# A change to a kernel

A Trainium2 kernel in Tile. Each change is traced through the code before it is run; then its result is given, and at the end why.

## The inputs

From the reference program:

~~~python
D_MODEL = 1024
BATCH = 1
SEQ = 1024
DEPTH = 1
N_BRANCH = 4
BRANCH_W = D_MODEL // 2
RW_N = 64
RW_H = BRANCH_W // RW_N
RW_DECAY_RANK = 64
RW_A_RANK = 64
RW_GN_EPS = 64e-5
RW_SHIFT_W = 3 * BRANCH_W + RW_DECAY_RANK + RW_A_RANK
GLA_H = 4
GLA_DV = BRANCH_W // GLA_H
GLA_DK = GLA_DV // 2
GLA_GATE_RANK = 16
GLA_LOGIT_NORM = 16.0
GLA_CHUNK = 32
ML_H = 4
ML_DV = BRANCH_W // ML_H
ML_DQK = ML_DV // 2
ML_CONV = 4
ML_CHUNK = 64
STAB_INIT = -1e30
HG_H = 4
HG_DK = BRANCH_W // HG_H
HG_DV = BRANCH_W // HG_H
HG_CHUNK = 32
NORM_EPS = 1e-6
COL_SIZES = (
    RW_SHIFT_W, BRANCH_W,
    GLA_H * GLA_DK, GLA_H * GLA_DK, BRANCH_W, GLA_GATE_RANK, BRANCH_W,
    2 * ML_H * ML_DQK, BRANCH_W, ML_H, ML_H, BRANCH_W,
    HG_H * HG_DK, HG_H * HG_DK, BRANCH_W, BRANCH_W,
    N_BRANCH * D_MODEL,
)
N_COLS = sum(COL_SIZES)
kernel_name = 'hybrid_rwkv7_gla_mlstm_hgrn2_gated_merge'
_first_inputs = setup_inputs
_narrow_inputs = setup_inputs
~~~

## The kernel

This version passes the check below. Parts that the changes do not touch are left out, as marked.

~~~python
import math
from contextlib import ExitStack
import concourse.bass as bass
import concourse.tile as tile
from concourse import mybir
from concourse._compat import with_exitstack
from concourse.masks import make_identity
F32 = mybir.dt.float32
F32R = mybir.dt.float32r
U32 = mybir.dt.uint32
AF = mybir.ActivationFunctionType
ALU = mybir.AluOpType
AX = mybir.AxisListType
PSUM = bass.MemoryType.PSUM
DRAM = bass.MemoryType.DRAM
P = 128
T = 1024
D = 1024
NH = 2
HT = T // NH
QT = T // 4
KC = D // P
BLK = P * P + P
BW = 512
KAPPA = math.exp(-0.5)
C_RW, C_RWZ = 0, 1664
C_GQ, C_GK, C_GV, C_GC, C_GZ = 2176, 2432, 2688, 3200, 3216
C_MQK, C_MV, C_MI, C_MF, C_MZ = 3728, 4240, 4752, 4756, 4760
C_HQ, C_HF, C_HI, C_HZ = 5272, 5784, 6296, 6808
C_MERGE = 7320
class Hybrid:
    def __init__(self, ctx, tc, ins, out, y_dram):
        self.ctx, self.tc, self.nc = ctx, tc, tc.nc
        self.i, self.out, self.y = ins, out, y_dram
        self.cp = ctx.enter_context(tc.tile_pool(name="const", bufs=1))
        self.wp = ctx.enter_context(tc.tile_pool(name="wts", bufs=2))
        self.ps = ctx.enter_context(tc.tile_pool(name="psum", bufs=1, space=PSUM))
        self.up = ctx.enter_context(tc.tile_pool(name="upool", bufs=1))
        self.n = 0
        self.dr = ctx.enter_context(tc.tile_pool(name="dram", bufs=1, space=DRAM))
    def nm(self, s):
        self.n += 1
        return f"{s}_{self.n}"
    def bank(self, tag, bufs, cols=512):
        return self.ps.tile([P, cols], F32, tag=tag, bufs=bufs, name=self.nm(tag))
    def pj(self):
        return self.bank("pj", 2)
    def iv(self):
        return self.bank("iv", 2)
    def sc(self):
        return self.bank("sc", 2)
    def yw(self):
        return self.bank("yw", 2)
    def h(self, s="h", cols=260):
        return self.wk.tile([P, cols], F32, tag=f"h{cols}", bufs=self.bufs[f"h{cols}"], name=self.nm(s))
    def e(self, s):
        return self.wk.tile([P, HT], F32, tag="e", bufs=self.bufs["e"], name=self.nm(s))
    def hin(self, s, tag="in"):
        return self.wk.tile([P, HT], F32, tag=tag, bufs=self.bufs[tag], name=self.nm(s))
    def pcol(self, name, i=0):
        o = self.prow[name] + i
        return self.PT[:, o : o + 1]
    def consts(self):
        nc, cp = self.nc, self.cp
        self.ident = cp.tile([P, P], F32, name="ident")
        make_identity(nc, self.ident[:])
        i = self.i
        rows = [
            ("c", i["c"], 8), ("norm_g", i["norm_g"], 8), ("ada_b", i["ada_b"], 24),
            ("mu", i["rw_mu"], 13), ("w0", i["rw_w0"], 4), ("a0", i["rw_a0"], 4),
            ("k_k", i["rw_k_k"], 4), ("k_a", i["rw_k_a"], 4), ("r_k", i["rw_r_k"], 4),
            ("ln_g", i["rw_ln_g"], 4), ("ln_b", i["rw_ln_b"], 4), ("gk_b", i["gla_gk_b"], 2),
            ("gla_g", i["gla_norm_g"], 4), ("ml_g", i["ml_norm_g"], 4), ("hg_g", i["hg_norm_g"], 4),
            ("lb", i["hg_lb_logits"], 4), ("conv", i["ml_conv_w"], 16),
        ]
        pr = cp.tile([P, P], F32, name="prow")
        nc.gpsimd.memset(pr[:], 0.0)
        self.prow, o = {}, 0
        for name, ap, n in rows:
            self.prow[name] = o
            if name == "conv":
                src = ap[0].rearrange("k (n p) -> (k n) p", p=P)
            else:
                src = ap.rearrange("a (n p) -> (a n) p", p=P)
            nc.gpsimd.dma_start(pr[o : o + n, :], src)
            o += n
        ps = self.iv()
        nc.tensor.transpose(ps[:, :P], pr[:], self.ident[:])
        self.PT = cp.tile([P, P], F32, name="PT")
        nc.vector.tensor_copy(self.PT[:], ps[:, :P])
        self.bo2 = cp.tile([P, 2], F32, name="bo2")
        nc.gpsimd.memset(self.bo2[:], 0.0)
        nc.gpsimd.memset(self.bo2[0:64, 0:1], 1.0)
        nc.gpsimd.memset(self.bo2[64:128, 1:2], 1.0)
        self.nhalf = cp.tile([P, 8], F32, name="nhalf")
        nc.vector.memset(self.nhalf[:], -0.5)
        PT, pr_ = self.PT, self.prow
        self.DV = cp.tile([P, 72], F32, name="DV")
        self.dv, o = {}, 0
        for name, src, n, s, b in (
            ("omm", "mu", 13, -1.0, 1.0), ("hw0", "w0", 4, 0.5, 0.0), ("ha0", "a0", 4, 0.5, 0.0),
            ("hka", "k_a", 4, 0.5, 0.0), ("omhka", "k_a", 4, -0.5, 1.0), ("hlg", "ln_g", 4, 0.25, 0.0),
            ("hlb", "ln_b", 4, 0.25, 0.0), ("hgla", "gla_g", 4, 0.25, 0.0), ("hml", "ml_g", 4, 0.25, 0.0),
            ("hhg", "hg_g", 4, 0.25, 0.0), ("conv", "conv", 16, 1.0, 0.0),
        ):
            q = pr_[src]
            nc.vector.tensor_scalar(self.DV[:, o : o + n], PT[:, q : q + n], s, b, ALU.mult, ALU.add)
            self.dv[name] = o
            if name == "conv":
                for tap in range(4):
                    v = self.DV[:, o + 4 * tap + 2 : o + 4 * tap + 4]
                    nc.vector.tensor_scalar_mul(v, v, 1.0 / 32)
            o += n
    def dcol(self, name, i=0):
        o = self.dv[name] + i
        return self.DV[:, o : o + 1]
    def make_u(self, first):
        nc, i = self.nc, self.i
        self.uh = [self.up.tile([P, KC, HT], F32R, name=f"uh{h}") for h in range(NH)]
        self.ul = [self.up.tile([P, KC, HT], F32R, name=f"ul{h}") for h in range(NH)]
        self.ada = self.cp.tile([P, 24], F32, name="ada")
        self.cond = self.cp.tile([P, 8], F32, name="cond")
        self.one = self.cp.tile([P, 1], F32, name="one")
        nc.vector.memset(self.one[:], 1.0)
        with self.tc.tile_pool(name="setup", bufs=1) as sp:
            xt = []
            for t in range(8):
                x = sp.tile([P, D], F32, name=f"x{t}")
                nc.sync.dma_start(x[:], i["x"][0, t * P : (t + 1) * P, :])
                xt.append(x)
            self.consts()
            aw = []
            for j in range(KC):
                w = sp.tile([P, KC, 2, P], F32, tag="adaw", bufs=4, name=f"adaw{j}")
                for s in range(2):
                    c0 = s * D + j * P
                    nc.sync.dma_start(w[:, :, s, :], i["ada_w"][0, :, c0 : c0 + P].rearrange("(k p) c -> p k c", p=P))
                aw.append(w)
                if j == 1:
                    ws = [self.wload([(0, self.win(c0))]) for c0 in first]
            ss = sp.tile([P, 8], F32, name="ss")
            rs = sp.tile([P, 8], F32, name="rs")
            xT = [sp.tile([P, HT], F32, name=f"xT{j}") for j in range(2 * KC)]
            for h in range(NH):
                for t in range(4 * h, 4 * h + 4):
                    sq = sp.tile([P, D], F32, tag="sq", bufs=2, name=f"sq{t}")
                    nc.scalar.activation(sq[:], xt[t][:], AF.Square, accum_out=ss[:, t : t + 1])
                    nc.gpsimd.tensor_scalar(rs[:, t : t + 1], ss[:, t : t + 1], 1.0 / D, 1e-6, ALU.mult, ALU.add)
                    nc.gpsimd.tensor_tensor(rs[:, t : t + 1], rs[:, t : t + 1], self.nhalf[:, 0:1], ALU.pow)
                    nc.vector.tensor_scalar_mul(xt[t][:], xt[t][:], rs[:, t : t + 1])
                for k in range(KC):
                    ps = self.iv()
                    for t in range(4):
                        nc.tensor.transpose(ps[:, t * P : (t + 1) * P], xt[4 * h + t][:, k * P : (k + 1) * P], self.ident[:])
                    nc.scalar.copy(xT[2 * k + h][:], ps[:])
            c = self.prow["c"]
            th = sp.tile([P, 8], F32, name="cth")
            hc = sp.tile([P, 8], F32, name="hc")
            nc.scalar.activation(th[:], self.PT[:, c : c + 8], AF.Tanh, scale=0.5)
            nc.vector.tensor_scalar_mul(hc[:], self.PT[:, c : c + 8], 0.5)
            nc.vector.scalar_tensor_tensor(self.cond[:], th[:], 1.0, hc[:], ALU.add, ALU.mult)
            b, g = self.prow["ada_b"], self.prow["norm_g"]
            sD = sp.tile([P, 8], F32, name="sD")
            aps = self.sc()
            pss = [[self.pj() for h in range(NH)], [self.yw() for h in range(NH)]][: len(first)]
            for j in range(KC):
                acc = sp.tile([P, 2, P], F32, tag="adacc", bufs=2, name=f"adacc{j}")
                for k in range(KC):
                    w = aw[j][:, k]
                    if k == 0:
                        nc.vector.tensor_scalar(acc[:], w, self.cond[:, k : k + 1], None, ALU.mult)
                    else:
                        nc.vector.scalar_tensor_tensor(acc[:], w, self.cond[:, k : k + 1], acc[:], ALU.mult, ALU.add)
                for s in range(2):
                    nc.tensor.matmul(aps[:, 8 * s + j : 8 * s + j + 1], lhsT=acc[:, s, :], rhs=self.one[:], start=True, stop=True)
                nc.vector.tensor_tensor(self.ada[:, j : 9 + j : 8], aps[:, j : 9 + j : 8], self.PT[:, b + j : b + 9 + j : 8], ALU.add)
                nc.vector.scalar_tensor_tensor(sD[:, j : j + 1], self.ada[:, 8 + j : 9 + j], 1.0, self.PT[:, g + j : g + j + 1], ALU.add, ALU.mult)
                for h in range(NH):
                    x, u = xT[2 * j + h], sp.tile([P, HT], F32, tag="u", bufs=3, name=f"u{j}{h}")
                    ab = dict(scale=sD[:, j : j + 1], bias=self.ada[:, j : j + 1])
                    nc.scalar.activation(u[:], x[:], AF.Identity, **ab)
                    nc.scalar.copy(self.uh[h][:, j, :], u[:])
                    nc.gpsimd.tensor_tensor(self.ul[h][:, j, :], u[:], self.uh[h][:, j, :].bitcast(F32), ALU.subtract)
                for (hi, lo), pp in zip(ws, pss):
                    for h in range(NH):
                        xh, xl = self.uh[h][:, j, :], self.ul[h][:, j, :]
                        nc.tensor.matmul(pp[h][:], lhsT=hi[:, j, :], rhs=xh, start=j == 0, stop=False)
                        nc.tensor.matmul(pp[h][:], lhsT=lo[:, j, :], rhs=xh, start=False, stop=False)
                        nc.tensor.matmul(pp[h][:], lhsT=hi[:, j, :], rhs=xl, start=False, stop=j == KC - 1)
        return pss
    def gate_col(self, j):
        nc = self.nc
        w = self.wp.tile([P, KC, P], F32, tag="wraw", bufs=1, name=self.nm("gw"))
        c0 = 2 * D + j * P
        nc.sync.dma_start(w[:], self.i["ada_w"][0, :, c0 : c0 + P].rearrange("(k p) c -> p k c", p=P))
        nc.gpsimd.tensor_tensor(w[:], w[:], self.cond[:].unsqueeze(2).broadcast_to([P, KC, P]), ALU.mult)
        a = self.sm.tile([P, P], F32, tag="gacc", bufs=1, name=self.nm("gacc"))
        nc.vector.reduce_sum(a[:], w[:].rearrange("p k c -> p c k"), axis=AX.X)
        ps = self.iv()
        nc.tensor.matmul(ps[:, 0:1], lhsT=a[:], rhs=self.one[:], start=True, stop=True)
        b = self.prow["ada_b"] + 16 + j
        nc.vector.tensor_tensor(self.ada[:, 16 + j : 17 + j], ps[:, 0:1], self.PT[:, b : b + 1], ALU.add)
    def wload(self, pieces, width=P, nk=KC):
        nc = self.nc
        raw = self.wp.tile([P, KC, P], F32, tag="wraw", bufs=1, name=self.nm("wraw"))
        lo = self.wp.tile([P, KC, P], F32R, tag="wlo", bufs=2, name=self.nm("wlo"))
        hi = self.wp.tile([P, KC, P], F32R, tag="whi", bufs=2, name=self.nm("whi"))
        if sum(p[1].shape[1] for p in pieces) < width:
            nc.gpsimd.memset(raw[:, :, :width], 0.0)
        for o, ap in pieces:
            nc.sync.dma_start(raw[:, :nk, o : o + ap.shape[1]], ap.rearrange("(k p) c -> p k c", p=P))
        nc.scalar.copy(hi[:, :nk, :width], raw[:, :nk, :width])
        nc.vector.tensor_tensor(lo[:, :nk, :width], raw[:, :nk, :width], hi[:, :nk, :width].bitcast(F32), ALU.subtract)
        return hi, lo
    def win(self, c0, n=P):
        return self.i["w_in"][0, :, c0 : c0 + n]
    def mm3(self, ps, hi, lo, xh, xl, nk, width=P):
        nc = self.nc
        for k in range(nk):
            a, b = hi[:, k, :width], lo[:, k, :width]
            nc.tensor.matmul(ps[:width, :], lhsT=a, rhs=xh[:, k, :], start=k == 0, stop=False)
            nc.tensor.matmul(ps[:width, :], lhsT=a, rhs=xl[:, k, :], start=False, stop=False)
            nc.tensor.matmul(ps[:width, :], lhsT=b, rhs=xh[:, k, :], start=False, stop=k == nk - 1)
    def project(self, c0, evac, pieces=None, width=P):
        hi, lo = self.wload(pieces or [(0, self.win(c0))], width)
        for h in range(NH):
            ps = self.pj()
            self.mm3(ps, hi, lo, self.uh[h], self.ul[h], KC, width)
            evac(h, ps)
    def silu2(self, src, name, scale=1.0, tag="in"):
        src = src[:, :HT]
        th = self.e("th")
        self.nc.scalar.activation(th[:], src, AF.Tanh, scale=0.5 / scale)
        o = self.hin(name, tag)
        self.nc.vector.scalar_tensor_tensor(o[:], th[:], 1.0, src, ALU.add, ALU.mult)
        return o
    def emit_y(self, m, q, ct, y):
        self.nc.sync.dma_start(self.y[m, q // 2, :, ct, (q % 2) * QT : (q % 2 + 1) * QT], y[:, :QT])
    def a_consts(self):
        nc, cp = self.nc, self.cp
        z = lambda n, shape: cp.tile(shape, F32, name=n)
# ... lines 242 to 250 left out
        for c in range(4):
            for r in range(2):
                for q in range(2):
                    strict = (q == 1) if c % 2 == 0 else (q == 0)
                    v = self.msk[64 * r : 64 * r + 64, c, 64 * q : 64 * q + 64]
                    nc.gpsimd.affine_select(out=v, in_=v, pattern=[[1, 64]], compare_op=ALU.is_ge, fill=0.0,
                                            base=-1 if strict else 0, channel_multiplier=-1)
        self.pmR = {}
        for s in (16, 32):
# ... lines 260 to 270 left out
        self.nd = [self.dr.tile([4, BLK], F32, name=f"nd{b}") for b in range(2)]
        self.xd = [self.dr.tile([8, BLK], F32, name=f"xd{b}") for b in range(2)]
# ... lines 273 to 283 left out
    def pair_mask(self, m, s, right_cols=False):
        nc = self.nc
        nb = 64 // s
        v = m[:].rearrange("p (b t) -> p b t", t=s)
        nc.gpsimd.memset(m[:], 1.0)
        lo = 0 if right_cols else s
        nc.gpsimd.affine_select(out=v, in_=v, pattern=[[-2 * s, nb], [0, s]], compare_op=ALU.is_ge, fill=0.0,
                                base=-lo, channel_multiplier=1)
        nc.gpsimd.affine_select(out=v, in_=v, pattern=[[2 * s, nb], [0, s]], compare_op=ALU.is_ge, fill=0.0,
                                base=lo + s - 1, channel_multiplier=-1)
    def shift_mix(self, ps, col, prev, half, o):
        nc = self.nc
        mu = self.pcol("mu", col)
        nc.scalar.activation(o[:], ps[:], AF.Copy, scale=self.dcol("omm", col))
        if half == 1:
            nc.vector.scalar_tensor_tensor(o[:, 0:1], prev[0][:], mu, o[:, 0:1], ALU.mult, ALU.add)
        else:
            prev[0] = self.sm.tile([P, 1], F32, tag="prev", bufs=6, name=self.nm("prev"))
            nc.vector.tensor_copy(prev[0][:], ps[:, HT - 1 : HT])
        nc.vector.scalar_tensor_tensor(o[:, 1:HT], ps[:, 0 : HT - 1], mu, o[:, 1:HT], ALU.mult, ALU.add)
    def a_code(self):
        nc = self.nc
        self.code, prev = [], [None]
        def ev(h, ps):
            t = self.cp.tile([P, HT], F32, name=f"code{h}")
            self.shift_mix(ps, 12, prev, h, t)
            nc.scalar.activation(t[0:64, :], t[0:64, :], AF.Tanh)
            self.code.append(t)
        for h in range(NH):
            ev(h, self.first[0][h])
    def a_proj(self, p):
        res = self.ast[p] = {}
        for nme, c0, col in (("r", C_RW + p * P, p), ("k", C_RW + 512 + p * P, 4 + p), ("v", C_RW + 1024 + p * P, 8 + p)):
            prev = [None]
            def ev(h, ps, nme=nme, col=col, prev=prev):
                o = res[nme, h] = self.hin(nme)
                self.shift_mix(ps, col, prev, h, o)
            if p == 0 and nme == "r":
                for h in range(NH):
                    ev(h, self.first[1][h])
            else:
                self.project(c0, ev)
    def a_all(self):
        st = self.ast
        items = [(p, q) for p in range(4) for q in range(4)]
        N = len(items)
        self.a_proj(0)
        S = [self.a_front(*items[0])]
        self.a_solve(S[0])
        S.append(self.a_front(*items[1]))
        gi = 0
        for n, (p, q) in enumerate(items):
            self.a_double(S[n])
            gi = self.a_chain(q, S[n], self.Gbd[p % 2], 0 if q == 0 else gi)
            if n + 1 < N:
                self.a_solve(S[n + 1])
            if n + 2 < N:
                S.append(self.a_front(*items[n + 2]))
            if q == 0:
                self.project(C_RWZ + p * P, lambda h, ps: st[p].__setitem__(("z", h), self.silu2(ps, "sz", tag="zz")))
            self.a_out(p, q, S[n], st[p]["z", q // 2])
            S[n] = None
            if q == 1 and p < 3:
                self.a_proj(p + 1)
            self.gates(GA[n])
            self.tails()
    def a_front(self, p, q):
        nc = self.nc
        r, k, v = (self.ast[p][n, q // 2][:, self.qsl(q)] for n in "rkv")
        c4 = lambda t, n=64: t.rearrange("p (c t) -> p c t", t=n)
        S_ = {}
        code = self.code[q // 2][:, (q % 2) * QT : (q % 2 + 1) * QT]
        sq = self.h("sq")
        nc.scalar.activation(sq[:, :QT], k, AF.Square, scale=self.pcol("k_k", p))
        pss = self.iv()
        for t in range(2):
            nc.tensor.matmul(pss[:, 2 * t : 2 * t + 2], lhsT=sq[:, t * P : (t + 1) * P], rhs=self.bo2[:], start=True, stop=True)
        rn = self.sm.tile([P, 4], F32, tag="rn", bufs=3, name=self.nm("rn"))
        nc.vector.tensor_scalar_max(rn[:], pss[:, 0:4], 1e-24)
        nc.gpsimd.tensor_tensor(rn[:], rn[:], self.nhalf[:, 0:4], ALU.pow)
        rb = self.h("rb")
        nc.vector.tensor_copy(c4(rb[:, :QT]), rn[:].unsqueeze(2).broadcast_to([P, 4, 64]))
        pw = self.iv()
        nc.tensor.matmul(pw[:, 0:QT], lhsT=self.wau[0:64, p * P : (p + 1) * P], rhs=code[0:64, :], start=True, stop=True)
        th = self.h("th")
# ... lines 369 to 373 left out
        S = self.h("S")
# ... lines 375 to 382 left out
        fa = self.sm.tile([P, 8], F32, tag="fa", bufs=4, name=self.nm("fa"))
# ... lines 384 to 387 left out
        S_["f"] = fa
        pa = self.iv()
        nc.tensor.matmul(pa[:, 0:QT], lhsT=self.wau[64:128, p * P : (p + 1) * P], rhs=code[64:128, :], start=True, stop=True)
        ta = self.h("ta")
# ... lines 392 to 396 left out
        VW = self.wk.tile([P, 2, 2, P], F32, tag="VW", bufs=self.bufs["VW"], name=self.nm("VW"))
        pv = self.iv()
        for t in range(2):
            nc.tensor.transpose(pv[:, t * P : (t + 1) * P], v[:, t * P : (t + 1) * P], self.ident[:])
        pv4 = pv[:, 0:QT].rearrange("p (c t) -> p c t", t=P)
        nc.scalar.copy(VW[0:64, :, 0, :], pv4[0:64, :, :])
        nc.scalar.copy(VW[64:128, :, 1, :], pv4[64:128, :, :])
        S_["VW"] = VW
        prn = self.iv()
        for t in range(2):
            nc.tensor.transpose(prn[:, t * P : (t + 1) * P], rb[:, t * P : (t + 1) * P], self.ident[:])
        kk = self.h("kk")
        nc.vector.scalar_tensor_tensor(kk[:, :QT], k, self.pcol("k_k", p), prn[:, 0:QT], ALU.mult, ALU.mult)
        AR = self.wk.tile([P, 2, 4, 64], F32, tag="AR", bufs=self.bufs["AR"], name=self.nm("AR"))
        KB = self.wk.tile([P, 2, 4, 64], F32, tag="KB", bufs=self.bufs["KB"], name=self.nm("KB"))
        q4 = lambda a: a.rearrange("p (c q) t -> p c q t", q=2)
        f4 = lambda t: t.rearrange("p (c q t) -> p c q t", q=2, t=64)
        nc.vector.scalar_tensor_tensor(AR[:, :, 1:3, :], f4(kk[:, :QT]), -1.0, q4(c4(E1[:], 65)[:, :, 0:64]), ALU.mult, ALU.mult)
        nc.vector.tensor_tensor(AR[:, :, 0:4:3, :], f4(r), q4(c4(E1[:], 65)[:, :, 1:65]), ALU.mult)
# ... lines 416 to 421 left out
        nc.vector.scalar_tensor_tensor(rk[:, :QT], r, self.pcol("r_k", p), kp[:, :QT], ALU.mult, ALU.mult)
        pb = self.iv()
        nc.tensor.matmul(pb[:, 0:QT], lhsT=self.boh[:], rhs=rk[:, :QT], start=True, stop=True)
        bv = self.wk.tile([P, QT], F32, tag="bv", bufs=self.bufs["bv"], name=self.nm("bv"))
        nc.vector.tensor_tensor(bv[:], v, pb[:, 0:QT], ALU.mult)
        S_["bv"] = bv
        SB = self.wk.tile([P, 4, 2, 192], F32, tag="SB", bufs=self.bufs["SB"], name=self.nm("SB"))
# ... lines 429 to 431 left out
        S_["ARf"] = ARf
        pt = self.iv()
        for j in range(4):
            nc.tensor.transpose(pt[:, j * P : (j + 1) * P], KBf[:, j * P : (j + 1) * P], self.ident[:])
        nc.scalar.copy(SB[:, :, :, 128:192], pt[:].rearrange("p (c h t) -> p c h t", h=2, t=64))
        for h in range(2):
# ... lines 438 to 444 left out
    def a_solve(self, st):
        nc = self.nc
        SB = st["SB"]
        NT, xr = self.NT[self.grp % 2], self.xr[self.grp % 2]
        nd, xd = self.nd[self.grp % 2], self.xd[self.grp % 2]
        XY = self.wk.tile([P, 2, 4, P], F32, tag="XY", bufs=self.bufs["XY"], name=self.nm("XY"))
# ... lines 451 to 454 left out
        nc.scalar.copy(NT4[64:128, :, :, 64:128], SB[64:128, 0:4:2, :, 64:128])
        blk = lambda t, g0, n: bass.AP(tensor=t.tensor, offset=t.offset + g0 * BLK, ap=[[P, P], [BLK, n], [1, P]])
        diag = lambda t, g0: bass.AP(tensor=t.tensor, offset=t.offset + g0 * BLK, ap=[[16 * P + 16, 32], [P, 16], [1, 16]])
        nc.sync.dma_start(blk(nd[:], 0, 4), NT[:])
        nb = self.wk.tile([32, 256], F32, tag="nb", bufs=2, name=self.nm("nb"))
# ... lines 460 to 462 left out
        for i in range(1, 16):
            tm = self.wk.tile([32, 240], F32, tag="tm", bufs=1, name=self.nm("tm"))
# ... lines 465 to 472 left out
    def a_double(self, st):
        nc = self.nc
        SB = st["SB"]
        X, Y, NT = st["X"], st["Y"], st["NT"]
        half = lambda a, s, z: a.rearrange("p (b q t) -> p b q t", q=2, t=s)[:, :, z, :]
        for s in (16, 32):
            pq = self.sc()
            for i in range(4):
                nc.tensor.matmul(pq[:, i * P : (i + 1) * P], lhsT=NT[:, i, :], rhs=X[:, i, :], start=True, stop=True)
            Q = self.wk.tile([P, 4, P], F32, tag="Q", bufs=self.bufs["Q"], name=self.nm("Q"))
# ... lines 483 to 510 left out
    def a_chain(self, q, st, G, gi):
        nc = self.nc
        SB, VW, ARf, fa = st["SB"], st["VW"], st["ARf"], st["f"]
        if q > 0:
# ... lines 515 to 518 left out
            gi += 1
        else:
            nc.gpsimd.memset(G[gi % 2][0:64, 0:64], 0.0)
            nc.gpsimd.memset(G[gi % 2][64:128, 64:128], 0.0)
        for c in range(4):
# ... lines 524 to 527 left out
            gi += 1
            yw = self.yw()
            mm = lambda o, l, r, **kw: nc.tensor.matmul(o, lhsT=l, rhs=r, skip_group_check=True, **kw)
            mm(yw[:, 0:P], ARf[:, c * P : (c + 1) * P], Gc[:], start=True, stop=False)
            Gf = self.sm.tile([P, 64], F32, tag="Gf", bufs=3, name=self.nm("Gf"))
            for h in range(2):
                hr = slice(64 * h, 64 * h + 64)
                nc.gpsimd.tensor_scalar(Gf[hr, :], Gc[hr, hr], fa[hr, c : c + 1], None, ALU.mult)
                mm(yw[ar, hr], SB[kr, c, h, ar], VW[kr, cp_, par, hr], start=False, stop=False)
            nc.vector.tensor_copy(VW[ar, cp_, par, :], yw[ar, 0:P])
            for h in range(2):
                hr = slice(64 * h, 64 * h + 64)
                mm(yw[hr, 128:192], SB[:, c, h, 128:192], VW[:, cp_, par, hr], start=False, stop=True)
            for h in range(2):
                hr = slice(64 * h, 64 * h + 64)
                mm(yw[kr, hr], SB[:, c, h, kr], VW[:, cp_, par, hr], start=False, stop=True)
            for h in range(2):
                hr = slice(64 * h, 64 * h + 64)
                nc.vector.scalar_tensor_tensor(Gn[hr, hr], yw[hr, 128:192], fa[hr, c : c + 1], Gf[hr, :], ALU.mult, ALU.add)
            nc.scalar.copy(VW[kr, cp_, 0, :], yw[kr, 0:P])
        return gi
    def a_out(self, p, q, st, sz):
        nc = self.nc
        y4 = st["VW"][:, :, 0, :].rearrange("p c (h t) -> p c h t", t=64)
        b4 = lambda a: a.rearrange("p (c h) -> p c h", h=2)
        f4 = lambda a: a[:, :QT].rearrange("p (c h t) -> p c h t", h=2, t=64)
        ms = self.sm.tile([P, 8], F32, tag="ms", bufs=3, name=self.nm("ms"))
        nc.vector.reduce_sum(b4(ms[:, 0:4]), y4, axis=AX.X)
        nc.gpsimd.tensor_scalar(ms[:, 0:4], ms[:, 0:4], -1.0 / 64, None, ALU.mult)
        d = self.h("d")
        nc.vector.tensor_tensor(f4(d), y4, b4(ms[:, 0:4]).unsqueeze(3).broadcast_to([P, 2, 2, 64]), ALU.add)
# ... lines 559 to 561 left out
        nc.gpsimd.tensor_scalar(ms[:, 4:8], ms[:, 4:8], 1.0 / 64, 64e-5, ALU.mult, ALU.add)
        nc.gpsimd.tensor_tensor(ms[:, 4:8], ms[:, 4:8], self.nhalf[:, 0:4], ALU.pow)
        nc.vector.tensor_tensor(f4(d), f4(d), b4(ms[:, 4:8]).unsqueeze(3).broadcast_to([P, 2, 2, 64]), ALU.mult)
        def tail():
            pt = self.yw()
            for t in range(2):
                nc.tensor.transpose(pt[:, t * P : (t + 1) * P], d[:, t * P : (t + 1) * P], self.ident[:])
            t1 = self.h("t1")
            nc.vector.scalar_tensor_tensor(t1[:, :QT], pt[:, 0:QT], self.dcol("hlg", p), st["bv"][:], ALU.mult, ALU.add)
            y = self.h("y")
            nc.vector.scalar_tensor_tensor(y[:, :QT], t1[:, :QT], self.dcol("hlb", p), sz[:, self.qsl(q)], ALU.add, ALU.mult)
            self.emit_y(0, q, p, y)
        self.late.append(tail)
    LV = (64, 32, 16, 8, 4, 2, 1)
    def g_consts(self):
        nc, cp = self.nc, self.cp
        self.pmL = {}
        for s in self.LV:
            self.pmL[s] = cp.tile([P, 64], F32, name=f"pmL{s}")
            self.pair_mask(self.pmL[s], s, right_cols=True)
        self.mres = {}
        for n in (32, 64, 128):
            m = cp.tile([P, QT], F32, name=f"mres{n}")
# ... lines 585 to 588 left out
        for b in range(2):
            t = cp.tile([P, 2, P], F32, name=f"AT{b}")
            nc.gpsimd.memset(t[:], 0.0)
            self.AT.append(t)
        self.atn = 0
        lb = self.prow["lb"]
        l = self.PT[:, lb : lb + 4]
        e = cp.tile([P, 4], F32, name="lbe")
        nc.vector.tensor_tensor(e[:], l, l, ALU.subtract)
        nc.scalar.activation(e[:], e[:], AF.Exp)
        r = cp.tile([P, 4], F32, name="lbr")
        nc.vector.reciprocal(r[:], e[:])
        nc.vector.tensor_tensor(e[:], e[:], r[:], ALU.mult)
        self.lb = cp.tile([P, 4], F32, name="lbt")
        nc.vector.tensor_tensor(self.lb[:], e[:], e[:], ALU.subtract)
        self.omlb = cp.tile([P, 4], F32, name="omlb")
        nc.vector.tensor_scalar(self.omlb[:], self.lb[:], -1.0, 1.0, ALU.mult, ALU.add)
    def cums(self, lg):
        out = {}
        for n in (32, 64, 128):
            c = self.h(f"c{n}")
            self.nc.vector.tensor_tensor_scan(c[:, :QT], self.mres[n][:], lg, 0.0, ALU.mult, ALU.add)
            out[n] = c
        return out
    def level_factor(self, s, cs, lg, scale):
        nc = self.nc
        sp = lambda t: t[:, :QT].rearrange("p (b z t) -> p b z t", z=2, t=s)
        x = self.h("lx")
        nb = QT // (2 * s)
        if s == 1:
            nc.scalar.activation(sp(x)[:, :, 1, :], sp(lg)[:, :, 1, :], AF.Exp, scale=scale)
            return x
        c = cs[64] if s == 64 else cs[32]
        ref = sp(c)[:, :, 0, s - 1 : s].broadcast_to([P, nb, s])
        e = self.h("le")
        nc.gpsimd.tensor_tensor(sp(e)[:, :, 0, :], ref, sp(c)[:, :, 0, :], ALU.subtract)
        if s >= 32:
            nc.scalar.activation(sp(x)[:, :, 0, :], sp(e)[:, :, 0, :], AF.Exp, scale=scale)
            nc.scalar.activation(sp(x)[:, :, 1, :], sp(c)[:, :, 1, :], AF.Exp, scale=scale)
        else:
            nc.gpsimd.tensor_tensor(sp(e)[:, :, 1, :], sp(c)[:, :, 1, :], ref, ALU.subtract)
            nc.scalar.activation(x[:, :QT], e[:, :QT], AF.Exp, scale=scale)
        return x
    def rms_out(self, m, q, ct, O, sz, g, eps):
        nc = self.nc
        ss = self.sm.tile([P, 2], F32, tag="ss", bufs=4, name=self.nm("ss"))
        O4 = O[:, :QT].rearrange("p (c t) -> p c t", t=P)
        on = self.h("on")
# ... lines 637 to 639 left out
        nc.gpsimd.tensor_scalar(ss[:], ss[:], 1.0 / P, eps, ALU.mult, ALU.add)
        nc.gpsimd.tensor_tensor(ss[:], ss[:], self.nhalf[:, 0:2], ALU.pow)
        nc.vector.tensor_tensor(on4, O4, ss[:].unsqueeze(2).broadcast_to([P, 2, P]), ALU.mult)
        def tail():
            pt = self.yw()
            for t in range(2):
                nc.tensor.transpose(pt[:, t * P : (t + 1) * P], on[:, t * P : (t + 1) * P], self.ident[:])
            y = self.h("y")
            nc.vector.scalar_tensor_tensor(y[:, :QT], pt[:, 0:QT], g, sz, ALU.mult, ALU.mult)
            self.emit_y(m, q, ct, y)
        self.late.append(tail)
    def tails(self):
        for f in self.late:
            f()
        self.late = []
    def silu_ev(self, name, R):
        return lambda h, ps: R.__setitem__((name, h), self.silu2(ps, name))
    def qcopy(self, name, R):
        def ev(h, ps):
            t = self.hin(name)
            self.nc.scalar.copy(t[:], ps[:])
            R[name, h] = t
        return ev
    @staticmethod
    def qsl(q):
        return slice((q % 2) * QT, (q % 2 + 1) * QT)
    def turn(self, src, name, cols=P, dst=None):
        nc = self.nc
        pv = self.iv()
        for t in range(2):
            nc.tensor.transpose(pv[:, t * P : (t + 1) * P], src[:, t * P : (t + 1) * P], self.ident[:])
        if name is None:
            return pv
        o = self.h(name)
        o4 = o[:, : 2 * cols].rearrange("p (c t) -> p c t", t=cols)
        nc.scalar.copy(o4[:, :, 0:P], pv[:, 0:QT].rearrange("p (c t) -> p c t", t=P))
        return o
    def d_unit(self, hd):
        nc = self.nc
        R = {}
        def ev_f(h, ps):
# ... lines 681 to 692 left out
            nc.scalar.activation(k[:], km[:], AF.Exp, scale=-1.0)
            nc.gpsimd.tensor_scalar(k[:], k[:], self.omlb[:, hd : hd + 1], None, ALU.mult)
            R["lg", h], R["k", h] = lg, k
        def quarter(q):
            if q == 0:
                R["S"] = self.sm.tile([P, P], F32, tag="dS", bufs=4, name=self.nm("dS"))
                nc.gpsimd.memset(R["S"][:], 0.0)
            R["S"] = self.d_quarter(hd, q, *(R[n, q // 2][:, self.qsl(q)] for n in ("q", "k", "lg", "v", "z")), R["S"])
        c = lambda c0, ev: (lambda: self.project(c0 + hd * P, ev))
        return [c(C_HF, ev_f), c(C_HQ, self.silu_ev("q", R)), c(C_HI, self.qcopy("v", R)), c(C_HZ, self.silu_ev("z", R))], quarter
    def d_quarter(self, hd, qi, q, k, lg, v, sz, S):
        nc = self.nc
        cs = self.cums(lg)
        c128 = cs[128]
        ch = lambda t: t[:, :QT].rearrange("p (c t) -> p c t", t=P)
        V = self.turn(v, "V")
        last = ch(c128)[:, :, P - 1 : P]
        f = self.sm.tile([P, 2], F32, tag="df", bufs=4, name=self.nm("df"))
# ... lines 711 to 721 left out
        Z = []
        for s in self.LV:
            x = self.level_factor(s, cs, lg, 1.0)
            sp = lambda t: t[:, :QT].rearrange("p (b z t) -> p b z t", z=2, t=s)
            nc.vector.tensor_tensor(sp(x)[:, :, 1, :], sp(x)[:, :, 1, :], sp(q)[:, :, 1, :], ALU.mult)
            if s > 1:
                nc.vector.tensor_tensor(sp(x)[:, :, 0, :], sp(x)[:, :, 0, :], sp(k)[:, :, 0, :], ALU.mult)
            Z.append(x)
        ps_ = self.iv()
        for c in range(2):
            cs_ = slice(c * P, (c + 1) * P)
            nc.tensor.matmul(ps_[:, cs_], lhsT=kT[:, cs_], rhs=V[:, cs_], start=True, stop=True)
        sc2 = [self.sc() for _ in range(2)]
        for li, s in enumerate(self.LV):
            for c in range(2):
                cc = slice(c * P, (c + 1) * P)
                lhs = (k if s == 1 else Z[li])[:, cc]
                rhs = Z[li][:, cc].rearrange("p (b z t) -> p b z t", z=2, t=s)[:, :, 1, :]
                nc.tensor.matmul(sc2[c][:, 64 * li : 64 * li + 64].rearrange("p (b t) -> p b t", t=s), lhsT=lhs, rhs=rhs,
# ... lines 741 to 743 left out
        AT = self.AT[self.atn % 2]
        self.atn += 1
        dq = self.sm.tile([P, 2], F32, tag="dq", bufs=4, name=self.nm("dq"))
# ... lines 747 to 752 left out
        O = self.h("O")
        for c in range(2):
            cc = slice(c * P, (c + 1) * P)
            po = self.yw()
            nc.tensor.matmul(po[:, 0:P], lhsT=AT[:, c, :], rhs=V[:, cc], start=True, stop=False)
            nc.tensor.matmul(po[:, 0:P], lhsT=qe[:, cc], rhs=S[:], start=False, stop=True)
            nc.vector.scalar_tensor_tensor(O[:, cc], V[:, cc], dq[:, c : c + 1], po[:, 0:P], ALU.mult, ALU.add)
            Sn = self.sm.tile([P, P], F32, tag="dS", bufs=4, name=self.nm("dS"))
            nc.vector.scalar_tensor_tensor(Sn[:], S[:], f[:, c : c + 1], ps_[:, cc], ALU.mult, ALU.add)
            S = Sn
        self.rms_out(3, qi, hd, O, sz, self.dcol("hhg", hd), 4e-6)
        return S
    def misc(self):
        nc, cp = self.nc, self.cp
        self.gup = cp.tile([16, 256], F32, name="gup")
        nc.sync.dma_start(self.gup[:], self.i["gla_gk_up"][0])
        bb = cp.tile([P, 1], F32, name="mlb")
# ... lines 770 to 773 left out
        def ev(h, ps):
            g = cp.tile([16, HT], F32, name=f"gcode{h}")
            nc.scalar.copy(g[:], ps[0:16, :])
            self.gcode.append(g)
            ip, lf = self.hin("ip"), self.hin("lf")
            self.ip.append(ip)
            self.lf.append(lf)
            nc.vector.tensor_scalar(ip[0:4, :HT], ps[32:36, :], bb[32:36, :], None, ALU.add)
            x, e = self.e("fx"), self.e("fe")
            nc.vector.tensor_scalar(x[0:4, :HT], ps[64:68, :], bb[64:68, :], None, ALU.add)
            nc.scalar.activation(e[0:4, :HT], x[0:4, :HT], AF.Abs)
            nc.scalar.activation(e[0:4, :HT], e[0:4, :HT], AF.Exp, scale=-1.0)
# ... lines 786 to 788 left out
    def b_consts(self):
        nc, cp = self.nc, self.cp
        self.Sbd = []
        for b in range(2):
            t = cp.tile([P, 2, P], F32, name=f"Sbd{b}")
            nc.gpsimd.memset(t[:], 0.0)
            self.Sbd.append(t)
    def b_unit(self, pr):
        nc = self.nc
        R = {}
        def quarter(q):
            if q == 0:
                for h in range(2):
                    nc.gpsimd.memset(self.Sbd[0][64 * h : 64 * h + 64, h, :], 0.0)
            g = lambda n: R[n, q // 2][:, self.qsl(q)]
            self.b_quarter(pr, q, g("q"), g("k"), [g("v0"), g("v1")], [g("z0"), g("z1")])
        c = lambda c0, ev: (lambda: self.project(c0, ev))
        return [
            c(C_GQ + pr * P, self.qcopy("q", R)), c(C_GK + pr * P, self.qcopy("k", R)),
            c(C_GV + 2 * pr * P, self.qcopy("v0", R)), c(C_GV + (2 * pr + 1) * P, self.qcopy("v1", R)),
            c(C_GZ + 2 * pr * P, self.silu_ev("z0", R)), c(C_GZ + (2 * pr + 1) * P, self.silu_ev("z1", R)),
        ], quarter
    def b_quarter(self, pr, qi, q, k, v, sz):
        nc = self.nc
        ch = lambda t: t[:, :QT].rearrange("p (c t) -> p c t", t=P)
        SC = 1.0 / 16
# ... lines 815 to 826 left out
        V = [self.turn(v[j], "V") for j in range(2)]
        last = ch(c128)[:, :, P - 1 : P]
        f = self.sm.tile([P, 2], F32, tag="df", bufs=4, name=self.nm("df"))
# ... lines 830 to 846 left out
        Z, R = [], []
        for s in self.LV:
# ... lines 849 to 851 left out
            r = self.wk.tile([P, 2, 2, 64], F32, tag="Zr", bufs=self.bufs["Zr"], name=self.nm("Zr"))
# ... lines 853 to 862 left out
        O = [self.h("O") for _ in range(2)]
        for c in range(2):
# ... lines 865 to 871 left out
            AT = self.AT[self.atn % 2]
# ... lines 873 to 878 left out
            dq = self.sm.tile([P, 2], F32, tag="dq", bufs=4, name=self.nm("dq"))
# ... lines 880 to 892 left out
    def c_consts(self):
        nc, cp = self.nc, self.cp
        W = NH * HT
        self.cm = cp.tile([P, 2, P], F32, name="cmask")
# ... lines 897 to 899 left out
        self.sel = cp.tile([4, 4, P], F32, name="sel")
# ... lines 901 to 903 left out
        self.sel2 = cp.tile([4, 4, 64], F32, name="sel2")
# ... lines 905 to 907 left out
        self.ca = cp.tile([4, W], F32, name="ca")
        self.ct = cp.tile([P, 8, 4, 4], F32, name="ctok")
        self.wc = cp.tile([P, 2, 8], F32, name="cwcb")
        wc = cp.tile([4, 8], F32, name="cwc")
# ... lines 912 to 914 left out
        for h in range(NH):
# ... lines 916 to 926 left out
            mp = self.sm.tile([4, 4], F32, tag="cmp", bufs=2, name=self.nm("cmp"))
# ... lines 928 to 945 left out
        for pr in range(2):
# ... lines 947 to 949 left out
    def c_unit(self, pr):
        nc = self.nc
        R = {}
        def conv_ev(name, ct, scale):
            prev = [None]
            def ev(h, ps):
                acc = self.e("cacc")
                w = lambda tap: self.dcol("conv", 4 * tap + ct)
                nc.scalar.activation(acc[:], ps[:], AF.Copy, scale=w(3))
                for d in (1, 2, 3):
                    nc.vector.scalar_tensor_tensor(acc[:, d:HT], ps[:, 0 : HT - d], w(3 - d), acc[:, d:HT], ALU.mult, ALU.add)
                    if h == 1:
                        nc.vector.scalar_tensor_tensor(acc[:, 0:d], prev[0][:, 3 - d : 3], w(3 - d), acc[:, 0:d], ALU.mult, ALU.add)
                if h == 0:
                    prev[0] = self.sm.tile([P, 3], F32, tag="cprev", bufs=3, name=self.nm("cprev"))
                    nc.vector.tensor_copy(prev[0][:], ps[:, HT - 3 : HT])
                R[name, h] = self.silu2(acc, name, scale)
            return ev
        def quarter(q):
            if q == 0:
                R["C"] = self.sm.tile([P, P + 1], F32, tag="cC", bufs=3, name=self.nm("cC"))
                nc.gpsimd.memset(R["C"][:], 0.0)
            g = lambda n: R[n, q // 2][:, self.qsl(q)]
            R["C"] = self.c_quarter(pr, q, g("q"), g("k"), [g("v0"), g("v1")], [g("z0"), g("z1")], R["C"])
# ... lines 974 to 993 left out
    def c_quarter(self, pr, qi, q, k, v, sz, C):
# ... lines 995 to 999 left out
        V = []
# ... lines 1001 to 1015 left out
        SD = []
# ... lines 1017 to 1027 left out
        for c in range(2):
            pc = self.iv()
            Cn = self.sm.tile([P, N1], F32, tag="cC", bufs=3, name=self.nm("cC"))
            for h in range(2):
# ... lines 1032 to 1036 left out
                t = self.sm.tile([P, N1], F32, tag="ctm", bufs=2, name=self.nm("ctm"))
# ... lines 1038 to 1040 left out
            C = Cn
        for h in range(2):
            st = self.sm.tile([P, 8], F32, tag="cst", bufs=4, name=self.nm("cst"))
# ... lines 1044 to 1056 left out
    def gates(self, n):
        nc = self.nc
        for _ in range(n):
            if not self.gl:
                return
            m, d = self.gl.pop(0)
            def ev(h, ps, m=m, d=d):
                g = self.gp.tile([P, HT], F32, tag="g", bufs=2, name=self.nm("g"))
                nc.scalar.activation(g[:], ps[:], AF.Tanh, scale=0.5)
                nc.scalar.dma_start(self.gdr[m, d, :, h, :], g[:])
            self.project(C_MERGE + D * m + d * P, ev)
    def yload(self, m, h):
        nc = self.nc
        t = self.p2.tile([P, 2, 4, HT], F32R, tag="yt", bufs=2, name=self.nm("yt"))
        for c in range(4):
            r = self.p2.tile([P, HT], F32, tag="yr", bufs=3, name=self.nm("yr"))
            nc.sync.dma_start(r[:], self.y[m, h, :, c, :])
            nc.scalar.copy(t[:, 0, c, :], r[:])
            nc.vector.tensor_tensor(t[:, 1, c, :], r[:], t[:, 0, c, :].bitcast(F32), ALU.subtract)
        return t
    def bload(self, m, d):
        nc = self.nc
        f = lambda t: t[:].rearrange("p k c -> p (k c)").rearrange("p (k c) -> p k c", c=2 * P)
        raw = self.wp.tile([P, KC, P], F32, tag="wraw", bufs=1, name=self.nm("wraw"))
        lo = self.wp.tile([P, KC, P], F32R, tag="wlo", bufs=2, name=self.nm("wlo"))
        hi = self.wp.tile([P, KC, P], F32R, tag="whi", bufs=2, name=self.nm("whi"))
        nc.sync.dma_start(f(raw), self.i["w_branch"][0, m, :, d * P : (d + 2) * P].rearrange("(k p) c -> p k c", p=P))
        nc.scalar.copy(hi[:], raw[:])
        nc.vector.tensor_tensor(lo[:], raw[:], hi[:].bitcast(F32), ALU.subtract)
        return f(hi), f(lo)
    def merge(self, order):
        nc = self.nc
        accum = lambda dt: self.p2.tile([P, NH, HT], dt, tag="acc", bufs=9, name=self.nm("acc"))
# ... lines 1090 to 1095 left out
        for mi, m in enumerate(order):
            if mi:
                y = [self.yload(m, h) for h in range(NH)]
            for d in range(KC):
# ... lines 1100 to 1102 left out
                th = self.p2.tile([P, NH, HT], F32, tag="th", bufs=2, name=self.nm("th"))
                nc.scalar.dma_start(th[:], self.gdr[m, d])
                if mi == 3:
                    mhi.append(accum(F32R))
                    mlo.append(self.p2.tile([P, NH, HT], F32R, name=f"mlo{d}"))
                for h in range(NH):
# ... lines 1109 to 1114 left out
                    g = self.p2.tile([P, HT], F32, tag="g", bufs=2, name=self.nm("g"))
# ... lines 1116 to 1126 left out
    def out_consts(self):
        nc, cp = self.nc, self.cp
        pt = self.iv()
        nc.tensor.transpose(pt[0:8, 0:P], self.ada[:, 16:24], self.ident[:])
        gr = cp.tile([8, P], F32, name="grow")
        nc.vector.tensor_copy(gr[:], pt[0:8, 0:P])
        gd = self.dr.tile([1, D], F32, name="gated")
        nc.sync.dma_start(gd[:].rearrange("a (k p) -> (a k) p", p=P), gr[:])
        self.gd = gd
    def wout_piece(self, n, j):
        nc = self.nc
        if j == 0:
            self.wo.append([self.up.tile([P, KC, HT], F32R, tag=f"{t}{n}", name=f"{t}o{n}") for t in ("uh", "ul")])
            self.gate = self.p2.tile([P, HT], F32, tag="gate", name=self.nm("gate"))
# ... lines 1141 to 1144 left out
        for k in range(2):
            r = self.p2.tile([P, HT], F32, tag="yr", bufs=3, name=self.nm("yr"))
# ... lines 1147 to 1152 left out
    def finish(self, mh, ml):
        nc, i, p2, wo = self.nc, self.i, self.p2, self.wo
        rows = [p2.tile([P, 4, D], F32, tag="yt", bufs=2, name=f"rows{j}") for j in range(2)]
        fg = rows[0][:, 1, :]
        nc.scalar.dma_start(fg, i["final_g"].unsqueeze(0).broadcast_to([P, D]))
        for t in range(8):
# ... lines 1159 to 1161 left out
            ss = p2.tile([P, 2], F32, tag="fss", bufs=2, name=self.nm("fss"))
# ... lines 1163 to 1181 left out
def hybrid_trunk_kernel(ctx, tc, x, c, norm_g, ada_w, ada_b, w_in, rw_mu, rw_w0, rw_w_up, rw_a0, rw_a_up, rw_k_k, rw_k_a,
# ... lines 1183 to 1187 left out
    ydr = k.dr.tile([4, NH, P, 4, HT], F32, name="ydram")
    k.y = ydr
    k.gdr = k.dr.tile([4, KC, P, NH, HT], F32, name="gdram")
# ... lines 1191 to 1193 left out
    cp = k.cp
    for units, consts, bufs in PARTS:
        with ExitStack() as c1:
            k.cp = c1.enter_context(tc.tile_pool(name="const1", bufs=1))
            k.wk = c1.enter_context(tc.tile_pool(name="wk", bufs=1))
            k.sm = c1.enter_context(tc.tile_pool(name="sm", bufs=2))
# ... lines 1200 to 1203 left out
    k.cp = cp
    k.p2 = ctx.enter_context(tc.tile_pool(name="p2", bufs=1))
    k.gp = k.p2
    k.finish(*k.merge((0, 1, 2, 3)))
GA = (1, 1, 1, 1) * 4
GB = ((0, 1, 0, 1),) * 4 + ((0, 0, 0, 1),) * 3 + ((1, 1, 1, 1),)
WO = ((0, 4), (0, 6), (1, 0), (1, 2), (1, 4), (1, 6), (2, 0), (2, 2))
PARTS = (
# ... lines 1212 to 1216 left out
_INS = ["x", "c", "norm_g", "ada_w", "ada_b", "w_in", "rw_mu", "rw_w0", "rw_w_up", "rw_a0", "rw_a_up", "rw_k_k", "rw_k_a",
        "rw_r_k", "rw_ln_g", "rw_ln_b", "gla_gk_up", "gla_gk_b", "gla_norm_g", "ml_conv_w", "ml_i_b", "ml_f_b", "ml_norm_g",
        "hg_lb_logits", "hg_norm_g", "w_branch", "w_out", "final_g"]
_OUTS = [((1, 1024, 1024), "float32")]
def kernel(**inputs):
# ... lines 1222 to 1228 left out
    for name in _INS:
        a = _np.ascontiguousarray(inputs[name])
        arrays[f"in_{name}_dram"] = a
        args.append(nc.dram_tensor(f"in_{name}_dram", a.shape, _mybir.dt.from_np(a.dtype), kind="ExternalInput").ap())
    for i, (shape, dtype) in enumerate(_OUTS):
        dt = _mybir.dt.from_np(_np.dtype(dtype))
        args.append(nc.dram_tensor(f"out_{i}_dram", shape, dt, kind="ExternalOutput").ap())
# ... lines 1236 to 1240 left out
~~~

## The check

Each version is built for the chip and then run in the instruction-level simulator with its race detector on. The run must end, and the outputs must be finite and agree with the reference within bounds. A version can fail by a data race, a semaphore race, a deadlock, NaN or inf, wrong values, a read of memory that it has not written, or a refusal by the build. The simulator fills memory that was never written with NaN and refuses most reads of bytes that still belong to an earlier tile. Tile gives a tile its slot at its first write; tiles of one tag take their slots in the order in which the code first writes them, while other ready work may be reordered; a deadlock over slots is found when the kernel is built.

## Change 1, to the kernel above

~~~diff
--- before.py
+++ after.py
@@ -60,7 +60,7 @@
     def pcol(self, name, i=0):
         o = self.prow[name] + i
         return self.PT[:, o : o + 1]
-    def consts(self):
+    def consts(self, sp):
         nc, cp = self.nc, self.cp
         self.ident = cp.tile([P, P], F32, name="ident")
         make_identity(nc, self.ident[:])
@@ -73,27 +73,37 @@
             ("gla_g", i["gla_norm_g"], 4), ("ml_g", i["ml_norm_g"], 4), ("hg_g", i["hg_norm_g"], 4),
             ("lb", i["hg_lb_logits"], 4), ("conv", i["ml_conv_w"], 16),
         ]
-        pr = cp.tile([P, P], F32, name="prow")
-        nc.gpsimd.memset(pr[:], 0.0)
-        self.prow, o = {}, 0
+        self.PT = cp.tile([P, P], F32, name="PT")
+        self.prow, o, self.loads = {}, 0, []
+        pr = None
         for name, ap, n in rows:
+            if name in ("c", "mu"):
+                o0, pr = o, sp.tile([P, P], F32, name=f"prow{o}")
             self.prow[name] = o
             if name == "conv":
                 src = ap[0].rearrange("k (n p) -> (k n) p", p=P)
             else:
                 src = ap.rearrange("a (n p) -> (a n) p", p=P)
-            nc.gpsimd.dma_start(pr[o : o + n, :], src)
+            load = lambda d=pr[o - o0 : o - o0 + n, :], src=src: nc.scalar.dma_start(d, src)
+            load() if o0 == 0 else self.loads.append(load)
             o += n
+            if name == "ada_b":
+                self.pturn(pr, 0, o)
+        self.prest = (pr, o0, o)
+        self.nhalf = cp.tile([P, 8], F32, name="nhalf")
+        nc.vector.memset(self.nhalf[:], -0.5)
+    def pturn(self, pr, o0, o1):
+        n = o1 - o0
         ps = self.iv()
-        nc.tensor.transpose(ps[:, :P], pr[:], self.ident[:])
-        self.PT = cp.tile([P, P], F32, name="PT")
-        nc.vector.tensor_copy(self.PT[:], ps[:, :P])
+        self.nc.tensor.transpose(ps[:, :n], pr[:n, :], self.ident[:n, :n])
+        self.nc.vector.tensor_copy(self.PT[:, o0:o1], ps[:, :n])
+    def consts2(self):
+        nc, cp = self.nc, self.cp
+        self.pturn(*self.prest)
         self.bo2 = cp.tile([P, 2], F32, name="bo2")
         nc.gpsimd.memset(self.bo2[:], 0.0)
         nc.gpsimd.memset(self.bo2[0:64, 0:1], 1.0)
         nc.gpsimd.memset(self.bo2[64:128, 1:2], 1.0)
-        self.nhalf = cp.tile([P, 8], F32, name="nhalf")
-        nc.vector.memset(self.nhalf[:], -0.5)
         PT, pr_ = self.PT, self.prow
         self.DV = cp.tile([P, 72], F32, name="DV")
         self.dv, o = {}, 0
@@ -123,12 +133,12 @@
         self.one = self.cp.tile([P, 1], F32, name="one")
         nc.vector.memset(self.one[:], 1.0)
         with self.tc.tile_pool(name="setup", bufs=1) as sp:
+            self.consts(sp)
             xt = []
             for t in range(8):
                 x = sp.tile([P, D], F32, name=f"x{t}")
                 nc.sync.dma_start(x[:], i["x"][0, t * P : (t + 1) * P, :])
                 xt.append(x)
-            self.consts()
             aw = []
             for j in range(KC):
                 w = sp.tile([P, KC, 2, P], F32, tag="adaw", bufs=4, name=f"adaw{j}")
@@ -153,6 +163,8 @@
                     for t in range(4):
                         nc.tensor.transpose(ps[:, t * P : (t + 1) * P], xt[4 * h + t][:, k * P : (k + 1) * P], self.ident[:])
                     nc.scalar.copy(xT[2 * k + h][:], ps[:])
+                    if self.loads:
+                        self.loads.pop(0)()
             c = self.prow["c"]
             th = sp.tile([P, 8], F32, name="cth")
             hc = sp.tile([P, 8], F32, name="hc")
@@ -181,6 +193,8 @@
                     nc.scalar.activation(u[:], x[:], AF.Identity, **ab)
                     nc.scalar.copy(self.uh[h][:, j, :], u[:])
                     nc.gpsimd.tensor_tensor(self.ul[h][:, j, :], u[:], self.uh[h][:, j, :].bitcast(F32), ALU.subtract)
+                if j == 2:
+                    self.consts2()
                 for (hi, lo), pp in zip(ws, pss):
                     for h in range(NH):
                         xh, xl = self.uh[h][:, j, :], self.ul[h][:, j, :]
~~~

### Trace

1. The diff, hunk by hunk.
 - `consts(self, sp)` now takes the setup pool.
 - The single `prow` tile in `cp`, its memset and its full 128-row transpose go. `PT` is allocated first. Two tiles `prow0` and `prow40` come from `sp`. Loads move from `nc.gpsimd` to `nc.scalar`, and those of the second tile are deferred as lambdas in `self.loads`. `nhalf` stays in `consts`.
 - New `pturn` transposes n rows through an `iv` bank into `PT[:, o0:o1]`. New `consts2` holds the second `pturn`, `bo2` and `DV`.
 - `self.consts(sp)` moves ahead of the x loads.
 - After each xT copy one deferred load is popped.
 - At `j == 2` in the ada loop `consts2` is called.

2. Row offsets by hand. c is at 0 (8 rows), norm_g at 8 (8), ada_b at 16 (24), so o = 40 after ada_b. Then mu is at 40 (13), w0 53, a0 57, k_k 61, k_a 65, r_k 69, ln_g 73, ln_b 77, gk_b 81 (2), gla_g 83, ml_g 87, hg_g 91, lb 95, conv 99 (16), ending at 115. For c, `o0, pr = o, sp.tile(...)` gives o0 = 0. For mu it gives o0 = 40. Slices of the second tile run 0:13, 13:17, and so on to 59:75 for conv, with no gap and inside 128 partitions.

3. Does a lambda capture a variable that later changes? `d=pr[o - o0 : o - o0 + n, :]` and `src=src` are default arguments, evaluated in each trip; only `nc` is a closure, and it is constant. The expression `load() if o0 == 0 else self.loads.append(load)` runs c, norm_g and ada_b at once, and stores the 17 - 3 = 14 others. Each has its own destination and source.

4. Are all 14 issued before their reader? The pop sits in the `k` loop under `h`: 2 x 8 = 16 trips. The first trip pops mu, the eighth pops gk_b, the fourteenth pops conv, and trips fifteen and sixteen find an empty list, guarded by `if self.loads:`. The ada loop starts after that, and `consts2` comes at its third trip, so in code order all 75 rows are written before the second transpose. Tile derives the DMA-to-PE waits from those accesses.

5. Does the loss of `memset(pr[:], 0.0)` expose unwritten rows? The transposes read `pr[:n, :]` with n = 40 and n = 115 - 40 = 75. Rows 0:8, 8:16 and 16:40 fill the first; step 2 fills the second. Rows above n are not read. The wait from memset to DMA goes with the memset, and it has no remaining object.

6. Shapes of `transpose(ps[:, :n], pr[:n, :], self.ident[:n, :n])`. The Trainium skill's TensorE page gives `out = in.T @ identity`: in [40, 128], identity [40, 40], out [128, 40]. The second call is [75, 128], [75, 75], out [128, 75]. Contraction lengths match, both operands start at partition 0, and the output is 160 or 300 bytes of one 2 KiB bank. The data is fp32, so an odd count of 75 does not meet the paired-slot behaviour of 1- and 2-byte transposes. The top-left block of an identity is an identity. `make_identity` precedes the first call.

7. `PT` columns 115 to 127 held zeros and are now never written. Who reads them? The highest named row is conv, 99 to 114. `DV` takes `PT[:, q : q + n]`, at most 99:115. `lb` reads 95:99. The strided ada read `PT[:, b + j : b + 9 + j : 8]` with b = 16, j = 7 covers 23 and 31. `gate_col` reads up to 16 + 16 + 7 = 39. `pcol` uses names inside the table. No printed line reaches 115.

8. Reads of `PT` before the second half exists. In make_u: cond from 0:8, ada_b columns 16 to 31, norm_g columns 8 to 15. All lie in 0:40, which the first `pturn` writes inside `consts`. `pcol("mu")`, `pcol("k_k")`, `dcol` and `bo2` are read in `shift_mix`, `a_front` and the tails. `shift_mix` needs the returned `pss` through `self.first`, so these come after make_u. Could j = 2 be skipped? KC = 8, so it is visited once.

9. `nhalf` is read by `nc.gpsimd.tensor_tensor(rs..., self.nhalf[:, 0:1], ALU.pow)` before `consts2`. Its memset was kept in `consts`, so it is written. `self.prow` is complete at the end of `consts`, including names whose data arrive later, so `self.prow["c"]` and `["ada_b"]` resolve.

10. Tile lifetimes. `prow0` and `prow40` carry distinct names in a bufs=1 pool, as `x0` to `x7` do; those eight must be live together, so names separate slots. `self.prest` holds `prow40`, and its last read is at j = 2, inside the `with` that owns `sp`. No later reference to `prest` is printed.

11. PSUM slots. `pturn` uses `iv`, bufs 2. The order of iv writers is first pturn, sixteen xT groups, second pturn. Each is evacuated by a copy (DVE or ACT) that needs nothing later. At j = 2 the accumulations sit in `pj` and `yw`, and `aps` in `sc`, so the transpose's start clears no open group: two live tiles share no bank.

12. Queue order on ACT. The three first DMAs have no predecessor except slots in fresh memory. Two `wload` copies of `hi` wait on sync's `wraw` loads, which sit behind adaw0 and adaw1 and ahead of adaw4, the first of the adaw loads to need a released slot. The deferred loads follow xT copies and write a fresh tile. Is there a cycle? The second `pturn` on PE waits for the loads, which in code order come behind ACT work that depends on x, rs and earlier PE transposes, all ahead of it. Adaw4 waits for the j = 0 accumulation, which needs `cond` from the first half only. No cycle closes.

13. Legality of ACT DMAs. The DMA page lets ACT issue plain copies; casts and accumulates need GpSimd. All these tiles are F32. The inputs' dtypes are not printed, though x and ada_w already go through sync into F32 tiles, and `out` is float32. The patterns keep a contiguous last dim of 128 and partitions in dim 0. Descriptor counts are a few dozen at most.

14. Space. In setup: x 32 KiB, adaw 32, xT 32, sq 8, adacc 2, u 6, together 112; uh and ul 64; weights 20: 196 KiB plus about 2 of constants. The change adds 1024 bytes to `sp` and removes 512 from `cp`, net 512, with about 9 KiB spare under 208. Later parts gain 512 bytes.

15. `hybrid_trunk_kernel` is partly left out, so a second caller of `consts` cannot be excluded there, though the printed call is in make_u. `DV` is built by the same operations on the same values, and its conv rescale follows its write.

16. Weighing. No step ended in a fault. The riskiest new access is the transpose of `pr[:75, :]` at j = 2; it closes on `self.loads.pop(0)()` running 14 times in 16 trips and on `pr[:n, :]` excluding unwritten rows. The dtype of the small inputs on the ACT queue is the leftover doubt. The forecast is that the version passes.

Verdict before the run: it passes the check (chance of passing: 93 in 100).

### Result

The version passed the check.

## Why change 1 passed

A near version deadlocked:

~~~text
DeadlockException: Deadlock detected!
Tile yw_29_416 (needed by I-417, InstMatmult from kernel.py::98) is waiting for a slot of tag 'yw' of pool 'psum' (bufs=2); all of that tag's slots are held by yw_27_327, yw_28_328.
Tile pj_37_720 (needed by I-721, InstMatmult from kernel.py::235) is waiting for a slot of tag 'pj' of pool 'psum' (bufs=2); all of that tag's slots are held by pj_25_325, pj_26_326.
Tile wraw_201_1380 (needed by I-1383, InstDMACopy from kernel.py::225) is waiting for a slot of tag 'wraw' of pool 'wts' (bufs=1); all of that tag's slots are held by wraw_189_1305.
[cut]
~~~

From that version to this one:

~~~diff
--- before.py
+++ after.py
@@ -95,5 +95,5 @@
     def pturn(self, pr, o0, o1):
         n = o1 - o0
-        ps = self.bank("yw", 2)
+        ps = self.iv()
         self.nc.tensor.transpose(ps[:, :n], pr[:n, :], self.ident[:n, :n])
         self.nc.vector.tensor_copy(self.PT[:, o0:o1], ps[:, :n])
~~~

The riskiest spot is the second `pturn`, called from `consts2` at `j == 2`. At that moment `pss` holds both `pj` banks and both `yw` banks. The products of j = 0 and 1 are already in them and `stop=j == KC - 1` is still to come. They are first read after make_u, by `shift_mix` through `self.first`.

The line that keeps this right is `ps = self.iv()`. Every earlier `iv` tile is read by a copy that needs only its own transposes, so a slot comes free.

The near version has `ps = self.bank("yw", 2)` there. Its message says that yw_29_416, needed by I-417 at kernel.py::98, waits while yw_27_327 and yw_28_328 hold the tag. The counter in `nm` identifies them: one name for the first `pturn`, six for two `wload` calls, sixteen for the xT groups and one for `aps` make 24, so `pss` takes `pj` 25 and 26 and `yw` 27 and 28, and the second `pturn` takes 29. Line 98 is the transpose in `pturn`. The holders' reader `shift_mix` takes `self.pcol("mu", col)` and `self.dcol("omm", col)`. Both come from the rows that this transpose delivers, so the wait closes on itself. The `pj` and `wraw` waits are likely consequences. The rule, that a tag with bufs=2 gives a third tile no slot until a holder is released, comes from the message and the code. The refused build reaches no chip.

The trace in hindsight. The forecast was right. Step 11 decided it: the transpose takes `iv`, while "At j = 2 the accumulations sit in `pj` and `yw`". It did not spell out that their readers need the second half of `PT`.

Step 4 has a false detail: "the eighth pops gk_b". The order is mu, w0, a0, k_k, k_a, r_k, ln_g, ln_b, gk_b, so the eighth is ln_b and gk_b is ninth. The count of 14 loads in 16 trips stands.

Step 11's `yw` claim rested on the length of `first`, which is set in left-out lines; the message's two held slots in each tag support it. Step 15 also touched left-out lines. The pass settles the doubts of steps 13 and 15 about input dtypes and another caller of `consts`, for the build and simulator.

To carry over. When a change inserts a PSUM tile in the middle of long accumulations, count the tag's slots still held at that point, and check whether the readers that would free them depend on the inserted tile's own result.
